# A change to a kernel

A Trainium2 kernel in Tile. Each change is traced through the code before it is run; then its result is given, and at the end why.

## The inputs

From the reference program:

~~~python
D_MODEL = 1024
BATCH = 1
SEQ = 1024
DEPTH = 1
CHUNK = 64
D_MIX = D_MODEL
EPS = 1e-6
GM_WIDTH = D_MIX // 4
GM_HEADS = 4
GM_HEAD_DIM = GM_WIDTH // GM_HEADS
GM_BLOCK = 128
CV_WIDTH = D_MIX // 4
CV_KERNEL = 31
DN_WIDTH = D_MIX // 2
DN_HEAD_DIM = 128
DN_HEADS = DN_WIDTH // DN_HEAD_DIM
DN_CONV = 4
D_FF = -(-8 * D_MODEL // (3 * 256)) * 256
SPLIT_SIZES = (GM_WIDTH, GM_WIDTH, CV_WIDTH, CV_WIDTH,
               DN_WIDTH, DN_WIDTH, DN_WIDTH, DN_WIDTH, DN_HEADS, DN_HEADS)
D_PROJ = 2 * GM_WIDTH + 2 * CV_WIDTH + 4 * DN_WIDTH + 2 * DN_HEADS
kernel_name = "hybrid_gmlp_conv_deltanet_block"
_first_inputs = setup_inputs
_narrow_inputs = setup_inputs
~~~

The reference program's inputs, by name, type and shape:

~~~text
x: float32 [1, 1024, 1024]
mix_norm_g: float32 [1, 1024]
w_in: float32 [1, 1024, 3080]
gm_ln_g: float32 [1, 256]
gm_ln_b: float32 [1, 256]
gm_ws: float32 [1, 4, 128, 128]
gm_bs: float32 [1, 4, 128]
cv_dw_w: float32 [1, 31, 256]
cv_dw_b: float32 [1, 256]
cv_ln_g: float32 [1, 256]
cv_ln_b: float32 [1, 256]
dn_conv_w: float32 [1, 4, 1536]
dn_a_log: float32 [1, 4]
dn_dt_bias: float32 [1, 4]
dn_norm_g: float32 [1, 128]
w_out: float32 [1, 1024, 1024]
ffn_norm_g: float32 [1, 1024]
w_gate: float32 [1, 1024, 2816]
w_up: float32 [1, 1024, 2816]
w_down: float32 [1, 2816, 1024]
final_norm_g: float32 [1024]
~~~

## The kernel

This version passes the check below. Parts that the changes do not touch are left out, as marked.

~~~python
from contextlib import ExitStack
import concourse.bass as bass
import concourse.tile as tile
from concourse import mybir
from concourse.masks import make_identity, make_upper_triangular
from concourse._compat import with_exitstack
F32 = mybir.dt.float32
F32R = mybir.dt.float32r
BF16 = mybir.dt.bfloat16
AF = mybir.ActivationFunctionType
ALU = mybir.AluOpType
PSUM = bass.MemoryType.PSUM
DRAM = bass.MemoryType.DRAM
P = 128
T = 1024
D = 1024
H = 512
KT = 8
NC = 8
NH = 4
WARM = 8
EPS = 1e-6
NEG = -1e30
FT = 22
GROUP = 8
LAST = 16
V_MIXG, V_FFNG, V_FING = 0, 8, 16
V_DWB, V_LNG, V_LNB, V_NG, V_BS = 24, 26, 28, 30, 31
V_CONV, V_DW = 35, 83
V_ALL = 145
@with_exitstack
def tile_kernel(ctx: ExitStack, tc: tile.TileContext, xT, wt, wub, wv, wout, wg, wu, wd, wdl,
                vecs, rows, wsT, out):
    nc = tc.nc
    PE, ACT, DVE, POOL = nc.tensor, nc.scalar, nc.vector, nc.gpsimd
    const = ctx.enter_context(tc.tile_pool(name="const", bufs=1))
    wp = ctx.enter_context(tc.tile_pool(name="wp", bufs=3))
    kqp = ctx.enter_context(tc.tile_pool(name="kqp", bufs=4))
    c4p = ctx.enter_context(tc.tile_pool(name="c4p", bufs=4))
    dp = ctx.enter_context(tc.tile_pool(name="dp", bufs=50))
    cvp = ctx.enter_context(tc.tile_pool(name="cvp", bufs=3))
    fp = ctx.enter_context(tc.tile_pool(name="fp", bufs=3))
    sp = ctx.enter_context(tc.tile_pool(name="sp", bufs=2))
    dram = ctx.enter_context(tc.tile_pool(name="dram", bufs=1, space=DRAM))
    pmm = ctx.enter_context(tc.tile_pool(name="pmm", bufs=4, space=PSUM))
    paux = ctx.enter_context(tc.tile_pool(name="paux", bufs=3, space=PSUM))
    pmisc = ctx.enter_context(tc.tile_pool(name="pmisc", bufs=1, space=PSUM))
    def dt(name, dtype=F32):
        return dp.tile([P, H], dtype, tag="d", name=name)
    def d3(name, dtype=F32):
        return dp.tile([P, NH, P], dtype, tag="d", name=name)
    def ft(name):
        return fp.tile([P, H], F32, tag="f", name=name)
    def c4(name, shape):
        return c4p.tile(shape, F32, tag="c4", name=name)
    def mm_ps(name):
        return pmm.tile([P, H], F32, tag="mm", name=name)
    def aux3(name):
        return paux.tile([P, NH, P], F32, tag="aux", name=name)
    def aux(name):
        return paux.tile([P, H], F32, tag="aux", name=name)
    def misc3(name):
        return pmisc.tile([P, NH, P], F32, tag="misc", name=name)
    def misc(name):
        return pmisc.tile([P, H], F32, tag="misc", name=name)
    def f32(ap):
        return ap.bitcast(F32)
    def split(src, name):
        hi, lo = dt(f"{name}_h", F32R), dt(f"{name}_l", F32R)
        ACT.copy(hi, src)
        DVE.tensor_tensor(lo, src, f32(hi), op=ALU.subtract)
        return hi, lo
    vec = const.tile([P, V_ALL], F32, name="vec")
# ... lines 74 to 76 left out
    ident = const.tile([P, P], F32, name="ident")
    packs = [dt(f"pack{i}") for i in range(2)]
    npack = 0
    def small(n=1):
        nonlocal npack
        if npack % 16 + n > 16:
            npack += 16 - npack % 16
        t, o = packs[npack // 16], (npack % 16) * 32
        npack += n
        v = t[:, o:o + 32 * n]
        return v.rearrange("p (c h) -> p c h", h=32 * n // NC)
    make_identity(nc, ident)
    make_upper_triangular(nc, tri, val=1.0, diag=True)
    ones = const.tile([P, P], F32, name="ones")
    DVE.memset(ones, 1.0)
    ps = misc("clock")
    for i in range(WARM):
        PE.matmul(ps[:, 0:P], lhsT=ones, rhs=ones, start=True, stop=True)
    epsc = const.tile([P, 1], F32, name="epsc")
    DVE.memset(epsc, EPS)
    ACT.copy(const.tile([P, 1], F32, name="first"), epsc)
    xh, xl = [[None, None] for _ in range(KT)], [[None, None] for _ in range(KT)]
    WH = 528
    def split_w(raw, name):
        n = raw.shape[1]
        hi, lo = (wp.tile([P, WH], F32R, tag=g, name=f"{name}_{g[0]}", bufs=6)[:, 0:n] for g in ("hi", "lo"))
        ACT.copy(hi, raw)
        DVE.tensor_tensor(lo, raw, f32(hi), op=ALU.subtract)
        return hi, lo
    def load_raw(src, name, n=1024):
        raw = wp.tile([P, 1024], F32, tag="raw", name=f"{name}_r", bufs=2)
        nc.sync.dma_start(raw[:, 0:n], src)
        return raw
    def load_w(src, name):
        raw = load_raw(src, name)
        return [split_w(raw[:, i * H:(i + 1) * H], f"{name}{i}") for i in range(2)]
    def cols(w, part, c):
        return w[c // H][part][:, c % H:c % H + P]
    PASSES = ((0, 0), (0, 1), (1, 0))
    NS = 3
    w0 = [[[wp.tile([P, WH], F32R, tag=g, name=f"w0{h}{i}_{g[0]}", bufs=6)[:, 0:H] for g in ("hi", "lo")]
           for i in range(2)] for h in range(NS)]
    w0t = [kqp.tile([P, 2, 1024], F32, tag="kq", name=f"w0r{i}") for i in range(2)]
    w0r = [w0t[h // 2][:, h % 2] for h in range(NS)]
    ps0 = [[(mm_ps if h < 2 else aux)(f"pk{h}{hf}") for hf in range(2)] for h in range(NS)]
    for kt in range(KT):
        raw = c4(f"xraw{kt}", [P, T])
# ... lines 124 to 137 left out
        for hf in range(2):
# ... lines 139 to 144 left out
        sqk = cvp.tile([P, T], F32, tag="cv", name=f"sqx{kt}")
# ... lines 146 to 150 left out
    def k_outer(kt):
        for h in range(NS):
            for a, b in PASSES:
                for hf in range(2):
                    PE.matmul(ps0[h][hf], lhsT=cols(w0[h], a, kt * P), rhs=(xh, xl)[b][kt][hf],
                              start=(kt == 0 and a + b == 0), stop=(kt == KT - 1 and a == 1))
# ... lines 157 to 159 left out
    rowc = const.tile([P, 8], F32, name="rowc")
    r = const.tile([P, NC], F32, name="r")
    rbc = [dt(f"rbc{i}") for i in range(2)]
    def token_sums(parts, w, name):
        ps = misc(f"ss{name}")
        for j, t in enumerate(parts):
            for i in range(w // P):
                PE.matmul(ps[:, i:i + 1], lhsT=t[:, i * P:(i + 1) * P], rhs=ones[:, 0:1], start=(i + j == 0),
                          stop=(j == len(parts) - 1), skip_group_check=True)
        return ps
    rt = const.tile([P, NC], F32, name="rt")
    ACT.activation(rt, token_sums([sqx], T, "x")[:, 0:NC], AF.Sqrt, bias=epsc, scale=1.0 / D)
    DVE.reciprocal(r, rt)
    for hf in range(2):
        ps = (misc3, aux3)[hf](f"rb{hf}")
# ... lines 175 to 182 left out
    def proj(wtile, name):
        ps = [mm_ps(f"{name}_{hf}") for hf in range(2)]
        for kt in range(KT):
            for a, b in PASSES:
                for hf in range(2):
                    proj.last = PE.matmul(ps[hf], lhsT=cols(wtile, a, kt * P), rhs=(xh, xl)[b][kt][hf],
                                          start=(kt == 0 and a + b == 0), stop=(kt == KT - 1 and a == 1))
        return ps
    def conv4_in(ps, name):
        pre = c4(f"pre{name}", [P, T + 4])
        POOL.memset(pre[:, 0:4], 0.0)
        for hf in range(2):
            DVE.tensor_tensor(pre[:, 4 + hf * H:4 + (hf + 1) * H], ps[hf], rbc[hf], op=ALU.mult)
        return pre
    def conv4(pre, ct, name):
        acc = c4(f"acc{name}", [P, T])
        w = lambda m: vec[:, V_CONV + 4 * ct + m:V_CONV + 4 * ct + m + 1]
        DVE.tensor_scalar(acc, pre[:, 1:1 + T], w(0), None, op0=ALU.mult)
        for m in range(1, 4):
            DVE.scalar_tensor_tensor(acc, pre[:, 1 + m:1 + m + T], w(m), acc, op0=ALU.mult, op1=ALU.add)
        return acc
    def cv_in(j, pg, pa):
        y = cvp.tile([P, T + 30], F32, tag="cv", name=f"cy{j}")
        POOL.memset(y[:, 0:30], 0.0)
        for hf in range(2):
            hs = slice(hf * H, (hf + 1) * H)
            g = ft(f"cg{j}{hf}")
            DVE.tensor_tensor(g, pg[hf], rbc[hf], op=ALU.mult)
            ACT.activation(g, g, AF.Sigmoid)
            DVE.tensor_tensor(g, g, rbc[hf], op=ALU.mult)
            DVE.tensor_tensor(y[:, 30 + hf * H:30 + (hf + 1) * H], pa[hf], g, op=ALU.mult)
        return y
    kh = [kqp.tile([P, NH, H], F32, tag="kq", name=f"k{i}") for i in range(2)]
    qh = [kqp.tile([P, NH, H], F32, tag="kq", name=f"q{i}") for i in range(2)]
    sums = [small(), small()]
    KTd = dram.tile([NC, P, NH, P], F32, name="KTd")
    def qk_head(pre, h, which):
        dst = (qh, kh)[which]
        acc = conv4(pre, 4 * which + h, f"{which}{h}")
        for hf in range(2):
# ... lines 223 to 226 left out
            for i in range(NH):
                junk = sp.tile([P, P], BF16, name="junk")
# ... lines 229 to 237 left out
    Md = dram.tile([P, NC * NH, P], F32, name="Md")
# ... lines 239 to 244 left out
    UGd = dram.tile([2, P, NH, 256], F32, name="UGd")
    wparts = [split_w(load_raw(wub[i], f"wub{i}", WH)[:, 0:WH], f"wub{i}") for i in range(4)]
    for c in range(NC):
        hf, i = divmod(c, NH)
        ps = mm_ps(f"pu{c}")
# ... lines 250 to 266 left out
    DVE.tensor_scalar(s1, e, 2.0, None, op0=ALU.add)
    DVE.reciprocal(s1, s1)
    DVE.tensor_tensor(s1, s1, e, op=ALU.mult)
    s2 = small()
    DVE.tensor_tensor(s2, s1, s1, op=ALU.mult)
# ... lines 272 to 275 left out
    DVE.scalar_tensor_tensor(pl, pl, 1.0, s1, op0=ALU.add, op1=ALU.mult)
    DVE.tensor_scalar(z, z, 0.0, None, op0=ALU.max)
    DVE.scalar_tensor_tensor(pl, pl, 2.0, z, op0=ALU.mult, op1=ALU.add)
    ea = const.tile([P, NH], F32, name="ea")
# ... lines 280 to 284 left out
    DVE.tensor_scalar(beta, beta, 1.0, None, op0=ALU.add)
    DVE.reciprocal(beta, beta)
    ssk = small()
    DVE.tensor_scalar(ssk, sums[1], EPS, None, op0=ALU.add)
    bk = small()
    DVE.reciprocal(bk, ssk)
    DVE.tensor_tensor(bk, bk, beta, op=ALU.mult)
# ... lines 292 to 296 left out
    gps = paux.tile([P, 2, NC, NH], F32, tag="aux", name="gps")
# ... lines 298 to 311 left out
    Gd = dram.tile([NC * NH, P], F32, name="Gd")
    grow = paux.tile([NC * NH, P], F32, tag="aux", name="grow")
# ... lines 314 to 318 left out
    LTd = dram.tile([P, NC * NH, P], F32, name="LTd")
    QKd = dram.tile([NC, P, NH, P], F32, name="QKd")
    VSd = dram.tile([NC, P, NH, P], F32, name="VSd")
    def blocks_of(t, b):
        bs = slice(32 * b, 32 * b + 32)
        return t[bs, :, bs].rearrange("j u i -> u j i")
    DTs = []
    for c in range(NC):
        DT = d3(f"DT{c}")
        nc.sync.dma_start(DT, Gd[c * NH:(c + 1) * NH].rearrange("(o h) i -> o h i", o=1).to_broadcast([P, NH, P]))
        POOL.affine_select(out=DT, in_=DT, compare_op=ALU.is_ge, fill=NEG, base=0,
                           pattern=[[0, NH], [1, P]], channel_multiplier=-1)
# ... lines 331 to 335 left out
    for c in range(NC):
        hf, i = divmod(c, NH)
        cs = slice(i * P, (i + 1) * P)
        us = slice(c * NH, (c + 1) * NH)
        DT = DTs[c]
# ... lines 341 to 348 left out
        POOL.tensor_tensor(lt, lt, DT, op=ALU.mult)
        nc.sync.dma_start(LTd[:, us], lt)
    blk = c4("blk", [P, 32, 32])
# ... lines 352 to 370 left out
        hf, i = divmod(c, NH)
# ... lines 372 to 375 left out
        DVE.tensor_tensor(DTs[c], pq, DTs[c], op=ALU.mult)
        nc.sync.dma_start(QKd[c], DTs[c])
    for h in range(NH):
        ps = proj(load_w(wt[12 + h], f"wv_{h}"), f"pv_{h}")
        acc = conv4(conv4_in(ps, f"v{h}"), 8 + h, f"v{h}")
        ACT.activation(acc, acc, AF.Silu)
        for hf in range(2):
            pt = aux3(f"vt{h}{hf}")
            for i in range(NH):
                c = hf * NH + i
                PE.transpose(pt[:, i], acc[:, c * P:(c + 1) * P], ident)
            t = d3(f"vs{h}{hf}")
            DVE.tensor_tensor(t, pt, sk[:, hf * NH:(hf + 1) * NH, h:h + 1].to_broadcast([P, NH, P]), op=ALU.mult)
            nc.sync.dma_start(VSd[hf * NH:(hf + 1) * NH, :, h].rearrange("c p v -> p c v"), t)
    def prep(c):
        hf, i = divmod(c, NH)
# ... lines 392 to 405 left out
        W = sp.tile([P, NH, 64], F32, tag="W", name="W")[:, :, 0:32]
        for k in up:
            ACT.copy(W[k], pw[k, :, 0:32])
        pm = aux3(f"pm{c}")
        for h in range(NH):
# ... lines 411 to 421 left out
        W2 = sp.tile([P, NH, 64], F32, tag="W", name="W2")
        ACT.copy(W2[64:128], pw[64:128, :, 0:64])
        pm = aux3(f"pm2{c}")
        for h in range(NH):
# ... lines 426 to 430 left out
    def yc_out(hf):
        yc[hf] = kqp.tile([P, NH, H], F32, tag="kq", name=f"yc{hf}")
        for h in range(NH):
            ps = aux3(f"yc{h}{hf}")
            for i2 in range(NH):
                PE.transpose(ps[:, i2], qh[hf][:, h, i2 * P:(i2 + 1) * P], ident)
            ACT.activation(yc[hf][:, h], ps.rearrange("p a b -> p (a b)"), AF.Copy, scale=vec[:, V_NG:V_NG + 1])
    so = small()
    rr = small()
    S = None
    ready = prep(0)
    for c in range(NC):
        hf, i = divmod(c, NH)
# ... lines 444 to 460 left out
        if c < NC - 1:
# ... lines 462 to 464 left out
            S = d3(f"Sn{c}")
            if c == 0:
                DVE.tensor_copy(S, pS)
            else:
                for h in range(NH):
                    DVE.scalar_tensor_tensor(S[:, h], So[:, h], egl[:, c, h:h + 1], pS[:, h],
# ... lines 471 to 481 left out
        if c > 0:
            DVE.tensor_tensor(o, po, o, op=ALU.add)
        else:
            ACT.copy(o, po)
        for h in range(NH):
            junk = sp.tile([P, P], BF16, name="junk")
# ... lines 488 to 496 left out
        if c == NH:
            yc_out(0)
            sg1 = kqp.tile([P, NH, H], F32, tag="kq", name="sg1")
    pg = proj(load_w(wt[3], "wcg1"), "pcg1")
    ycv.append(cv_in(1, pg, proj(load_w(wt[1], "wca1"), "pca1")))
    yab = dram.tile([2, 2, P, H], F32, name="yab")
    def rstd_of(dst, mvt, name):
        t = const.tile([P, NC], F32, name=f"sd{name}")
        ACT.activation(t, mvt[:, :, 1], AF.Sqrt, bias=epsc)
        DVE.reciprocal(dst, t)
    wsm = fp.tile([P, NH, P], F32, tag="f", name="wsm")
    nc.sync.dma_start(wsm, wsT)
    for h in range(NH):
        POOL.affine_select(out=wsm[:, h], in_=wsm[:, h], compare_op=ALU.is_ge, fill=0.0, base=0,
                           pattern=[[1, P]], channel_multiplier=-1)
    wparts = [w for i in range(2) for w in load_w(wv[i], f"wv{i}")]
    ug = [c4(f"ugr{i}", [P, NH, 256]) for i in range(2)]
    for hf in range(2):
        nc.sync.dma_start(ug[hf], UGd[hf])
    vg = [c4(f"vg{i}", [P, NH, 256]) for i in range(2)]
    mv = const.tile([P, NC, 2], F32, name="mv")
    for c in range(NC):
        hf, i = divmod(c, NH)
        ps = mm_ps(f"pv{c}")
        for kt in range(KT):
            hi, lo = wparts[kt // 2]
            o = (kt % 2) * 256
            for a, b in ((xh, hi), (xl, hi), (xh, lo)):
                PE.matmul(ps[:, 0:256], lhsT=a[kt][hf][:, i * P:(i + 1) * P], rhs=b[:, o:o + 256],
                          start=(kt == 0 and a is xh and b is hi), stop=(kt == KT - 1 and b is lo))
        ACT.activation(vg[hf][:, i], ps[:, 0:256], AF.Gelu, scale=r[:, c:c + 1])
        st = sp.tile([P, 6], F32, name="st")
        DVE.bn_stats(st, vg[hf][:, i])
        DVE.bn_aggr(mv[:, c], st)
    def gating():
        gr = const.tile([P, NC], F32, name="gr")
        rstd_of(gr, mv, "g")
        for c in range(NC):
            hf, i = divmod(c, NH)
            DVE.tensor_scalar(vg[hf][:, i], vg[hf][:, i], mv[:, c, 0:1], gr[:, c:c + 1],
                              op0=ALU.subtract, op1=ALU.mult)
        for hf in range(2):
            POOL.tensor_tensor(vg[hf], vg[hf], rowb[:, None, 0:256].to_broadcast([P, NH, 256]), op=ALU.mult)
# ... lines 540 to 549 left out
        for kt in range(2):
            for hf in range(2):
# ... lines 552 to 554 left out
                y = ft(f"yat{kt}{hf}")
                ACT.copy(y, ps.rearrange("p a b -> p (a b)"))
                nc.sync.dma_start(yab[kt, hf], y)
    for h in range(NH):
        ps = proj(load_w(wt[16 + h], f"wg_{h}"), f"pg_{h}")
        for hf in range(2):
            t = sg1[:, h] if hf else ft(f"sg{h}")
            DVE.tensor_tensor(t, ps[hf], rbc[hf], op=ALU.mult)
            ACT.activation(t, t, AF.Silu)
# ... lines 564 to 569 left out
    mvc = const.tile([P, NC, 2], F32, name="mvc")
    cr = const.tile([P, NC], F32, name="cr")
    sdc = const.tile([P, NC], F32, name="sdc")
    ca = [cvp.tile([P, T], F32, tag="cv", name=f"ca{j}") for j in range(2)]
    for j in range(2):
        for hf in range(2):
# ... lines 576 to 581 left out
    def conv_out(hf):
        cc = slice(hf * NH, (hf + 1) * NH)
        ytk = c4(f"ytk{hf}", [P, NH, 256])
        for i2 in range(2):
            ps = misc3(f"cvt{hf}{i2}")
            for i in range(2):
                c = hf * NH + 2 * i2 + i
                for j in range(2):
                    PE.transpose(ps[:, 2 * i + j], ca[j][:, c * P:(c + 1) * P], ident)
            ACT.copy(ytk[:, 2 * i2:2 * i2 + 2], ps.rearrange("p (a b) c -> p a (b c)", a=2))
            for i in range(2 * i2, 2 * i2 + 2):
                st = sp.tile([P, 6], F32, name="st")
# ... lines 594 to 597 left out
        for i in range(NH):
            c = hf * NH + i
            DVE.tensor_scalar(ytk[:, i], ytk[:, i], mvc[:, c, 0:1], cr[:, c:c + 1], op0=ALU.subtract, op1=ALU.mult)
        ys = []
        for j in range(2):
# ... lines 603 to 612 left out
    X1d = dram.tile([KT, 2, P, H], F32, name="X1d")
    HB = KT // 2
    def block(tiles):
        return [t[:, i] for t in tiles for i in range(t.shape[1])]
    def split_b(blk, k, src):
        ACT.copy(blk[0][k], src)
        DVE.tensor_tensor(blk[1][k], src, f32(blk[0][k]), op=ALU.subtract)
    def mix_in(hf):
        for kt in range(2):
            t = c4(f"ya{kt}{hf}", [P, H])
            nc.sync.dma_start(t, yab[kt, hf])
            mix[hf][kt] = split(t, f"mya{kt}{hf}")
        for h in range(NH):
            if hf == 1:
                POOL.tensor_tensor(yc[1][:, h], yc[1][:, h], sg1[:, h], op=ALU.mult)
            mix[hf][4 + h] = split(yc[hf][:, h], f"myc{h}{hf}")
    def mix_conv(hf):
        for kt, y in enumerate(conv_out(hf)):
            mix[hf][2 + kt] = split(y, f"myb{kt}{hf}")
    def out_mm(ps, n, hf, wtile, kts):
        for kt in kts:
            for a, b in PASSES:
                out_mm.last = PE.matmul(ps, lhsT=cols(wtile, a, kt * P), rhs=mix[hf][kt][b],
                                        start=(kt == 0 and a + b == 0), stop=(kt == 3 and a == 1))
    def token_scale(ps, w, name):
        n = w // P
        t = sp.tile([P, NH], F32, tag="ts", name=f"ts{name}")[:, 0:n]
        ACT.activation(t, ps[:, 0:n], AF.Sqrt, bias=epsc, scale=1.0 / D)
        DVE.reciprocal(t, t)
        rb = misc(f"rw{name}")
        for i in range(n):
            PE.matmul(rb[:, i * P:(i + 1) * P], lhsT=t[:, i:i + 1].to_broadcast([P, P]), rhs=ident,
                      start=(i == 0), stop=True, skip_group_check=True)
        return rb
    def warm(t):
        j = sp.tile([P, 1], F32, tag="warm", name="warm")
        ACT.activation(j, t[:, 0:1], AF.Sqrt)
    def scale(hf, n):
        t = x1[hf][n]
        DVE.scalar_tensor_tensor(t, t, vec[:, V_FFNG + n:V_FFNG + n + 1], rh[hf], op0=ALU.mult, op1=ALU.mult)
    def block_h2(n0, src):
        bt = [block([kqp.tile([P, HB, H], F32R, tag="kq", name=f"b{n0}{i}")]) for i in range(2)]
        for k in range(HB):
            scale(0, n0 + k)
            split_b(bt, k, src[n0 + k])
        return bt
    b0, b1 = x1
    sq, rh = {}, {}
    mix_in(0)
    mix_conv(0)
    for hf in range(2):
        acc = ft(f"sqa{hf}")
        n = 0
        for grp in ((3, 1, 1, 1, 1, 1) if hf == 0 else (1,) * KT):
            ns = range(n, n + grp)
            pss = [mm_ps(f"po{hf}{m}") for m in ns]
# ... lines 669 to 671 left out
            for ps, m, wtile in zip(pss, ns, wts):
                out_mm(ps, m, hf, wtile, (2, 3))
            if hf == 1 and n == 1:
                with tc.issue_after(out_mm.last.ins):
                    rh[0] = token_scale(token_sums(sq[0], H, "x0"), H, "x0")
                B11, B21 = (block_h2(n0, b0) for n0 in (0, HB))
            for ps, m in zip(pss, ns):
                dst = x1[hf][m] = dt(f"x1{hf}{m}")
                xr = ft(f"xr{hf}{m}")
                nc.sync.dma_start(xr, xT[m, :, hf * H:(hf + 1) * H])
                DVE.tensor_tensor(dst, ps, xr, op=ALU.add)
                nc.sync.dma_start(X1d[m, hf], dst)
                if m == 0:
                    ACT.activation(acc, dst, AF.Square)
                    warm(acc)
                else:
                    ACT.activation(xr, dst, AF.Square)
                    if m < KT - 1 or hf == 0:
                        POOL.tensor_tensor(acc, acc, xr, op=ALU.add)
            n += grp
            if n == 3 and hf == 0:
                mix_in(1)
            if n == 6 and hf == 0:
                mix_conv(1)
        sq[hf] = (acc, xr) if hf else (acc,)
    def product(ps, w, blk, first, last):
        for k in range(HB):
            for a, b in PASSES:
                PE.matmul(ps, lhsT=w[a][:, k * P:(k + 1) * P], rhs=blk[b][k], start=(first and k == 0 and a + b == 0),
                          stop=(last and k == HB - 1 and a == 1), skip_group_check=True)
    class Matrix:
        def __init__(self, src, f, name, blk):
            self.src, self.f, self.name, self.blk, self.row = src, f, name, blk, {}
        def load(self, i):
            self.row[i] = load_raw(self.src[self.f + i], f"{self.name}{i}")
        def part(self, i, j):
            return self.row[i][:, j * H:(j + 1) * H]
        def weights12(self):
            n = self.name
            self.w1, self.w2 = split_w(self.part(0, 0), f"w1{n}"), split_w(self.part(0, 1), f"w2{n}")
        def begin(self, mid=None):
            n = self.name
            self.X, Y = mm_ps(f"X{n}"), aux(f"Y{n}")
            product(self.X, self.w1, self.blk["B11"], True, False)
            if mid:
                mid()
            self.c11 = dt(f"c11{n}")
            ACT.copy(self.c11, self.X)
            product(Y, self.w2, self.blk["B21"], True, True)
            DVE.tensor_tensor(self.c11, Y, self.c11, op=ALU.add)
        def sums(self):
            n = self.name
            a11, a12, a21, a22 = (self.part(i, j) for i in range(2) for j in range(2))
            self.s1, self.s2, self.s3 = (dt(f"s{i}{n}") for i in range(1, 4))
            POOL.tensor_tensor(self.s1, a21, a22, op=ALU.add)
            POOL.tensor_tensor(self.s2, self.s1, a11, op=ALU.subtract)
            POOL.tensor_tensor(self.s3, a11, a21, op=ALU.subtract)
        def weights65(self):
            self.w6, self.w5 = split_w(self.s2, f"w6{self.name}"), split_w(self.s1, f"w5{self.name}")
        def weights74(self):
            self.w7, self.w4 = split_w(self.s3, f"w7{self.name}"), split_w(self.part(1, 1), f"w4{self.name}")
        def weights3(self, eng=None):
            (eng or POOL).tensor_tensor(self.s2, self.part(0, 1), self.s2, op=ALU.subtract)
            self.w3 = split_w(self.s2, f"w3{self.name}")
        def weights(self):
            self.sums()
            self.weights65()
            self.weights74()
            self.weights3()
        def product5(self):
            self.Z = aux(f"Z{self.name}")
            product(self.Z, self.w5, self.blk["T1"], True, False)
        def product6(self):
            product(self.X, self.w6, self.blk["T2"], False, False)
            self.c12 = dt(f"c12{self.name}")
            ACT.copy(self.c12, self.X)
        def product7(self):
            product(self.X, self.w7, self.blk["T3"], False, False)
            self.c22 = dt(f"c22{self.name}")
            ACT.copy(self.c22, self.X)
            DVE.tensor_tensor(self.c22, self.Z, self.c22, op=ALU.add)
        def end(self):
            product(self.X, self.w4, self.blk["T4"], False, True)
            product(self.Z, self.w3, self.blk["B22"], False, True)
            DVE.tensor_tensor(self.c12, self.Z, self.c12, op=ALU.add)
        def product3(self):
            self.W = misc(f"W{self.name}")
            product(self.W, self.w3, self.blk["B22"], True, True)
        def end4(self):
            product(self.X, self.w4, self.blk["T4"], False, True)
            for ps in (self.Z, self.W):
                DVE.tensor_tensor(self.c12, ps, self.c12, op=ALU.add)
    ffn = {"B11": B11, "B21": B21}
    seq = [Matrix(src, 2 * p, f"{n}{p}", ffn) for p in range(FT // 2) for src, n in ((wg, "g"), (wu, "u"))]
    def first(m, mid=None):
        m.load(0)
        if isinstance(m, Down):
            m.load(1)
        m.weights12()
        m.begin(mid)
    def rest(m, both=False):
        for i in range(0 if both else 2 if isinstance(m, Down) else 1, 2):
            m.load(i)
        m.weights()
    def sums1():
        sq[1] = token_sums(sq[1], H, "x1")
    T1, T2, T4 = (ffn.setdefault(t, [[None] * HB for i in range(2)]) for t in ("T1", "T2", "T4"))
    def split_d(blk, k, src, name):
        blk[0][k], blk[1][k] = split(src, f"{name}{k}")
    def tiles_b22(name):
        return [block([c4p.tile([P, 2, H], F32R, tag="c4", name=f"B22{name}{i}{j}") for j in range(2)])
                for i in range(2)]
    def tiles_t3(name):
        return [block([cvp.tile([P, 2, H], F32R, tag="cv", name=f"T3h{name}{i}") for i in range(2)]),
                block([cvp.tile([P, 2, H], F32R, tag="cv", name=f"T3l{name}")])
                + [dt(f"T3l{name}{k}", F32R) for k in range(2)]]
    for m in (seq[1], seq[2], seq[3]):
        m.load(0)
        m.weights12()
    m = seq[0]
    seq[1].begin(sums1)
    rh[1] = token_scale(sq[1], H, "x1")
    for i in range(2):
        m.load(i)
    m.sums()
    m.weights12()
    for k in range(HB):
        scale(1, k)
        (POOL if k % 2 else DVE).tensor_tensor(b0[k], b1[k], b0[k], op=ALU.subtract)
        split_d(T1, k, b0[k], "T1")
    m.weights65()
    seq[2].begin()
    for k in range(HB):
        scale(1, HB + k)
        DVE.tensor_tensor(b0[k], b1[HB + k], b0[k], op=ALU.subtract)
        split_d(T2, k, b0[k], "T2")
    seq[3].begin()
    B22 = ffn["B22"] = tiles_b22("")
    for k in range(HB):
        split_b(B22, k, b1[HB + k])
    m.weights3()
    m.weights74()
    m.begin()
    T3 = ffn["T3"] = tiles_t3("")
    for k in range(HB):
        POOL.tensor_tensor(b1[k], b1[HB + k], b1[k], op=ALU.subtract)
        split_b(T3, k, b1[k])
    m.product5()
    m.product6()
    m.product3()
    for k in range(HB):
        POOL.tensor_tensor(b0[HB + k], b0[HB + k], b0[k], op=ALU.subtract)
        split_d(T4, k, b0[HB + k], "T4")
    ff = {}
    FFd = dram.tile([FT, 2, P, H], F32, name="FFd")
    def gate_out(g):
        for t in (g.c11, g.c22, g.c12):
            ACT.activation(t, t, AF.Silu)
        g.c21 = dt(f"c21{g.name}")
        ACT.activation(g.c21, g.X, AF.Silu)
    def up_out(g, u):
        f = g.f
        DVE.tensor_tensor(g.c21, u.X, g.c21, op=ALU.mult)
        for a, b in ((g.c11, u.c11), (g.c22, u.c22), (g.c12, u.c12)):
            DVE.tensor_tensor(a, a, b, op=ALU.mult)
        for i, hf, t in ((0, 0, g.c11), (1, 1, g.c22), (1, 0, g.c21), (0, 1, g.c12)):
            nc.sync.dma_start(FFd[f + i, hf], t)
    class Down(Matrix):
        def load(self, j):
            self.row[j] = load_raw(self.src[j, self.f // 2], f"{self.name}{j}")
        def part(self, i, j):
            return self.row[j][:, i * H:(i + 1) * H]
        def acc(self, i, hf):
            t = dt(f"xa{self.name}{i}{hf}")
            nc.sync.dma_start(t, X1d[self.f + i, hf])
            return t
        def put(self, i, hf, t):
            nc.sync.dma_start(X1d[self.f + i, hf], t)
        def begin(self, mid=None):
            n = self.name
            self.X, Y = mm_ps(f"X{n}"), aux(f"Y{n}")
            self.x11, self.x12 = self.acc(0, 0), self.acc(0, 1)
            product(self.X, self.w1, self.blk["B11"], True, False)
            c = dt(f"c11{n}")
            ACT.copy(c, self.X)
            product(Y, self.w2, self.blk["B21"], True, True)
            DVE.tensor_tensor(self.x11, Y, self.x11, op=ALU.add)
            POOL.tensor_tensor(self.x11, self.x11, c, op=ALU.add)
            self.put(0, 0, self.x11)
        def product6(self):
            product(self.X, self.w6, self.blk["T2"], False, False)
            DVE.tensor_tensor(self.x12, self.X, self.x12, op=ALU.add)
        def product7(self):
            product(self.X, self.w7, self.blk["T3"], False, False)
            self.x22, self.x21 = self.acc(1, 1), self.acc(1, 0)
            c = dt(f"c22{self.name}")
            ACT.copy(c, self.X)
            DVE.tensor_tensor(self.x22, self.Z, self.x22, op=ALU.add)
            POOL.tensor_tensor(self.x22, self.x22, c, op=ALU.add)
            self.put(1, 1, self.x22)
        def end(self):
            product(self.X, self.w4, self.blk["T4"], False, True)
            DVE.tensor_tensor(self.x21, self.X, self.x21, op=ALU.add)
            self.put(1, 0, self.x21)
            product(self.Z, self.w3, self.blk["B22"], False, True)
            DVE.tensor_tensor(self.x12, self.Z, self.x12, op=ALU.add)
            self.put(0, 1, self.x12)
    class Group:
        def __init__(self, gi):
            self.gi, self.blk, self.raw = gi, {}, [[None] * GROUP for hf in range(2)]
        def load(self, k):
            for hf in range(2):
                t = self.raw[hf][k] = dt(f"fr{self.gi}{k}{hf}")
                nc.sync.dma_start(t, FFd[GROUP * self.gi + k, hf])
        def first_rows(self, n):
            src = self.raw[0][n * HB:(n + 1) * HB]
            bt = self.blk[("B11", "B21")[n]] = [
                block([kqp.tile([P, HB, H], F32R, tag="kq", name=f"fb{self.gi}{n}{i}")]) for i in range(2)]
            for k in range(HB):
                split_b(bt, k, src[k])
        def t1(self):
            b0, b1 = self.raw
            T = self.blk["T1"] = [[None] * HB for i in range(2)]
            for k in range(HB):
                (POOL if k % 2 else DVE).tensor_tensor(b0[k], b1[k], b0[k], op=ALU.subtract)
                split_d(T, k, b0[k], f"fT1{self.gi}")
        def t2(self):
            b0, b1 = self.raw
            T = self.blk["T2"] = [[None] * HB for i in range(2)]
            for k in range(HB):
                (POOL if k % 2 else DVE).tensor_tensor(b0[k], b1[HB + k], b0[k], op=ALU.subtract)
                split_d(T, k, b0[k], f"fT2{self.gi}")
        def t3(self):
            b0, b1 = self.raw
            T = self.blk["T3"] = tiles_t3(f"f{self.gi}")
            B = self.blk["B22"] = tiles_b22(f"f{self.gi}")
            for k in range(HB):
                POOL.tensor_tensor(b1[k], b1[HB + k], b1[k], op=ALU.subtract)
                split_b(T, k, b1[k])
            for k in range(HB):
                split_b(B, k, b1[HB + k])
        def t4(self):
            b0, b1 = self.raw
            T = self.blk["T4"] = [[None] * HB for i in range(2)]
            for k in range(HB):
                POOL.tensor_tensor(b0[HB + k], b0[HB + k], b0[k], op=ALU.subtract)
                split_d(T, k, b0[HB + k], f"fT4{self.gi}")
    groups = [Group(gi) for gi in range(LAST // GROUP)]
    opener = {}
    for gr in groups:
        opener[len(seq)] = gr
        seq += [Down(wd[2 * gr.gi:2 * gr.gi + 2], n, f"d{gr.gi}{n}", gr.blk) for n in range(0, KT, 2)]
    raws = {}
    def load_late(f, hf):
        raws[f, hf] = dt(f"fr{f}{hf}")
        nc.sync.dma_start(raws[f, hf], FFd[f, hf])
    def split_late(f, hf):
        ff[f, hf] = split(raws[f, hf], f"ff{f}{hf}")
    def down(ps, terms, hf, first=True, last=True, cs=slice(0, H)):
        for i, (wtile, c, f) in enumerate(terms):
            for a, b in PASSES:
                PE.matmul(ps[:, 0:cs.stop - cs.start], lhsT=cols(wtile, a, c), rhs=ff[f, hf][b][:, cs],
                          start=(first and i + a + b == 0), stop=(last and i == len(terms) - 1 and a == 1),
                          skip_group_check=True)
    def group_terms(n, wtile):
        return [(wtile, (n % 2) * H + k * P, LAST + k) for k in range(4)]
    xf = {}
    def last_tiles():
        for hf in range(2):
            for i in range(2):
                t = kqp.tile([P, HB, H], F32, tag="kq", name=f"xf{hf}{i}")
                for k in range(HB):
                    xf[HB * i + k, hf] = t[:, k]
        for n in range(KT):
            for hf in range(2):
                nc.sync.dma_start(xf[n, hf], X1d[n, hf])
    def open_late(n):
        ps = mm_ps(f"pdl{n}0")
        down(ps, group_terms(n, wlate[n & 6]), 0, last=False)
        return ps
    for i, m in enumerate(seq):
        nxt = seq[i + 1] if i + 1 < len(seq) else None
        new = opener.get(i + 1)
        if nxt is None:
            for k in range(6):
                load_late(LAST + k, 0)
        elif i + 4 in opener or i + 3 in opener:
            gr = opener.get(i + 4) or opener.get(i + 3)
            for k in range(HB):
                gr.load(k + (0 if i + 4 in opener else HB))
        if i > 0:
            m.product6()
            if new:
                new.first_rows(0)
            m.product5()
            if new:
                new.first_rows(1)
        m.product7()
        if new:
            new.t1()
        if nxt is None:
            for k in range(4):
                split_late(LAST + k, 0)
            wlate = {n: load_w(wd[LAST // 4, n // 2], f"wd{n}") for n in (0, 2)}
            opened = [open_late(0)]
        elif i >= 3:
            first(nxt)
        if new:
            new.t2()
        if nxt is not None:
            rest(nxt, i < 3)
        if 0 < i < 3:
            m.product3()
        if i < 3:
            m.end4()
        else:
            m.end()
        if new:
            new.t3()
            new.t4()
        if i < FT:
            if i % 2 == 0:
                gate_out(m)
                g = m
            else:
                up_out(g, m)
    last_tiles()
    for k in range(6):
        load_late(LAST + k, 1)
    for k in (4, 5):
        split_late(LAST + k, 0)
    for k in range(6):
        split_late(LAST + k, 1)
    opened += [open_late(n) for n in (1, 2, 3)]
    def load_d(src, name):
        raw = load_raw(src, name)
        return [split(raw[:, j * H:(j + 1) * H], f"{name}{j}") for j in range(2)]
    wl = load_d(wdl[0], "wdl0")
    wlate[4] = load_w(wd[LAST // 4, 2], "wd4")
    wl = wl + load_d(wdl[1], "wdl1")
    wlate[6] = load_d(wd[LAST // 4, 3], "wd6")
    def finish(c0, c1, sums):
        hf, w = c0 // H, c1 - c0
        cs = slice(c0 - hf * H, c1 - hf * H)
        rb = token_scale(token_sums(sums, w, f"f{c0}"), w, f"f{c0}")
        if c0 != H:
            rs = ft(f"rs{c0}")
            ACT.copy(rs[:, 0:w], rb[:, 0:w])
        yield
        for n in range(0, KT, 2):
            t = dp.tile([P, 2, w], F32, tag="d", name=f"out{n}{c0}") if w == 256 else None
            for i in range(2):
                o, x, g = t[:, i] if w == 256 else dt(f"out{n + i}{c0}"), xf[n + i, hf][:, cs], vec[:, V_FING + n + i:V_FING + n + i + 1]
                if n + i in (0, 2, 4) and c0 != H:
                    ACT.activation(x, x, AF.Copy, scale=g)
                    POOL.tensor_tensor(o, x, rs[:, 0:w], op=ALU.mult)
                else:
                    DVE.scalar_tensor_tensor(o, x, g, rb[:, 0:w], op0=ALU.mult, op1=ALU.mult)
                if w != 256:
# ... lines 1031 to 1035 left out
    for c0, c1 in ((0, H), (H, H + H // 2), (H + H // 2, T)):
        hf, w = c0 // H, c1 - c0
        cs = slice(c0 - hf * H, c1 - hf * H)
        acc = dt(f"sqf{c0}")
        apart = KT - 2 if c1 == T else KT
        parts = [acc]
        for j, n in enumerate(range(KT)):
            terms = [(wl, n * 2 * P + k * P, LAST + 4 + k) for k in range(2)]
            if n < 4 and c0 == 0:
                ps = opened[n]
                down(ps, terms, hf, first=False)
            else:
                ps = mm_ps(f"pdl{n}{c0}")
                down(ps, group_terms(n, wlate[n & 6]) + terms, hf, cs=cs)
            dst = xf[n, hf][:, cs]
            added = DVE.tensor_tensor(dst, ps[:, 0:w], dst, op=ALU.add).ins
            if j == 0:
                ACT.activation(acc[:, 0:w], dst, AF.Square)
                if c0 == 0:
                    warm(acc)
            else:
                t = dt(f"sqt{n}{c0}")
                ACT.activation(t[:, 0:w], dst, AF.Square)
                if j < apart:
                    POOL.tensor_tensor(acc[:, 0:w], acc[:, 0:w], t[:, 0:w], op=ALU.add)
                else:
                    parts.append(t)
            if j >= 1:
                next(pend, None)
        with tc.issue_after(added):
            for _ in pend:
                pass
        pend = finish(c0, c1, parts)
    for _ in pend:
        pass
def _layout(np, i):
    def c(a):
        return np.ascontiguousarray(a)
    def tiles(w):
        k, n = w.shape
        return c(w.reshape(k // P, P, n // P, P).transpose(2, 1, 0, 3)).reshape(n // P, P, k)
    def col(a):
        return c(a.reshape(-1, P).T)
    x = i["x"][0]
    w = i["w_in"][0]
    ub = np.concatenate([w[:, 0:256], w[:, 3072:3080]], axis=1).reshape(KT, P, 264).transpose(1, 0, 2)
    wub = c(ub.reshape(P, 4, 2 * 264).transpose(1, 0, 2))
    wv = c(w[:, 256:512].reshape(2, 4, P, 256).transpose(0, 2, 1, 3)).reshape(2, P, 1024)
    d = i["w_down"][0]
    d5 = d[0:20 * P].reshape(5, 4, P, 4, 2, P)
    wd = c(d5.transpose(0, 3, 2, 4, 1, 5)).reshape(5, 4, P, 1024)
    dl = d[20 * P:].reshape(2, P, 2, 4, P)
    wdl = c(dl.transpose(2, 1, 3, 0, 4)).reshape(2, P, 1024)
# ... lines 1089 to 1094 left out
    return {
        "xT": c(x.T).reshape(KT, P, T),
        "wt": tiles(w[:, 512:3072]), "wub": wub, "wv": wv, "wout": tiles(i["w_out"][0]),
        "wg": tiles(i["w_gate"][0]), "wu": tiles(i["w_up"][0]), "wd": wd, "wdl": wdl,
        "vecs": c(vecs), "rows": c(rows), "wsT": c(i["gm_ws"][0].transpose(2, 0, 1)),
    }
def kernel(**inputs):
# ... lines 1102 to 1105 left out
    from concourse.bass_utils import run_bass_kernel_spmd as _run
    nc = _bacc.Bacc("TRN2", target_bir_lowering=False, num_devices=1)
    arrays, args = {}, []
    for name, a in _layout(_np, {k: _np.asarray(v) for k, v in inputs.items()}).items():
        arrays[f"in_{name}_dram"] = a
        args.append(nc.dram_tensor(f"in_{name}_dram", a.shape, _mybir.dt.from_np(a.dtype), kind="ExternalInput").ap())
    args.append(nc.dram_tensor("out_0_dram", (D, T), F32, kind="ExternalOutput").ap())
# ... lines 1113 to 1117 left out
~~~

## The check

Each version is built for the chip and then run in the instruction-level simulator with its race detector on. The run must end, and the outputs must be finite and agree with the reference within bounds. A version can fail by a data race, a semaphore race, a deadlock, NaN or inf, wrong values, a read of memory that it has not written, or a refusal by the build. The simulator fills memory that was never written with NaN and refuses most reads of bytes that still belong to an earlier tile. Tile gives a tile its slot at its first write; tiles of one tag take their slots in the order in which the code first writes them, while other ready work may be reordered; a deadlock over slots is found when the kernel is built.

## Change 1, to the kernel above

~~~diff
--- before.py
+++ after.py
@@ -703,7 +703,7 @@
         def __init__(self, src, f, name, blk):
             self.src, self.f, self.name, self.blk, self.row = src, f, name, blk, {}
         def load(self, i):
-            self.row[i] = load_raw(self.src[self.f + i], f"{self.name}{i}")
+            self.row[i] = load_raw(self.src[self.f[i]], f"{self.name}{i}")
         def part(self, i, j):
             return self.row[i][:, j * H:(j + 1) * H]
         def weights12(self):
@@ -762,7 +762,10 @@
             for ps in (self.Z, self.W):
                 DVE.tensor_tensor(self.c12, ps, self.c12, op=ALU.add)
     ffn = {"B11": B11, "B21": B21}
-    seq = [Matrix(src, 2 * p, f"{n}{p}", ffn) for p in range(FT // 2) for src, n in ((wg, "g"), (wu, "u"))]
+    pairs = [(GROUP * (p // HB) + p % HB + HB * i) if p < LAST // 2 else 2 * p + i
+             for p in range(FT // 2) for i in range(2)]
+    seq = [Matrix(src, pairs[2 * p:2 * p + 2], f"{n}{p}", ffn)
+           for p in range(FT // 2) for src, n in ((wg, "g"), (wu, "u"))]
     def first(m, mid=None):
         m.load(0)
         if isinstance(m, Down):
@@ -823,108 +826,98 @@
         POOL.tensor_tensor(b0[HB + k], b0[HB + k], b0[k], op=ALU.subtract)
         split_d(T4, k, b0[HB + k], "T4")
     ff = {}
-    FFd = dram.tile([FT, 2, P, H], F32, name="FFd")
+    PARTS = ("B11", "B21", "T2", "T1", "T3", "T4", "B22")
+    FFd = dram.tile([LAST // 2, len(PARTS), P, H], F32, name="FFd")
+    FLd = dram.tile([FT - LAST, 2, P, H], F32, name="FLd")
     def gate_out(g):
         for t in (g.c11, g.c22, g.c12):
             ACT.activation(t, t, AF.Silu)
         g.c21 = dt(f"c21{g.name}")
         ACT.activation(g.c21, g.X, AF.Silu)
-    def up_out(g, u):
-        f = g.f
+    def up_out(g, u, p):
         DVE.tensor_tensor(g.c21, u.X, g.c21, op=ALU.mult)
-        for a, b in ((g.c11, u.c11), (g.c22, u.c22), (g.c12, u.c12)):
+        for a, b in ((g.c11, u.c11), (g.c12, u.c12), (g.c22, u.c22)):
             DVE.tensor_tensor(a, a, b, op=ALU.mult)
-        for i, hf, t in ((0, 0, g.c11), (1, 1, g.c22), (1, 0, g.c21), (0, 1, g.c12)):
-            nc.sync.dma_start(FFd[f + i, hf], t)
+        if p >= LAST // 2:
+            for i, hf, t in ((0, 0, g.c11), (0, 1, g.c12), (1, 1, g.c22), (1, 0, g.c21)):
+                nc.sync.dma_start(FLd[g.f[i] - LAST, hf], t)
+            return
+        t1, t2, t4 = (dt(f"T{i}{p}") for i in (1, 2, 4))
+        DVE.tensor_tensor(t1, g.c12, g.c11, op=ALU.subtract)
+        DVE.tensor_tensor(t2, g.c22, t1, op=ALU.subtract)
+        DVE.tensor_tensor(g.c12, g.c22, g.c12, op=ALU.subtract)
+        DVE.tensor_tensor(t4, g.c21, t2, op=ALU.subtract)
+        for i, t in enumerate((g.c11, g.c21, t2, t1, g.c12, t4, g.c22)):
+            nc.sync.dma_start(FFd[p, i], t)
     class Down(Matrix):
         def load(self, j):
-            self.row[j] = load_raw(self.src[j, self.f // 2], f"{self.name}{j}")
+            self.row[j] = load_raw(self.src[j, self.f[0] // 2], f"{self.name}{j}")
         def part(self, i, j):
             return self.row[j][:, i * H:(i + 1) * H]
         def acc(self, i, hf):
-            t = dt(f"xa{self.name}{i}{hf}")
-            nc.sync.dma_start(t, X1d[self.f + i, hf])
-            return t
-        def put(self, i, hf, t):
-            nc.sync.dma_start(X1d[self.f + i, hf], t)
+            t = self.x[i, hf] = dt(f"xa{self.name}{i}{hf}")
+            nc.sync.dma_start(t, X1d[self.f[i], hf])
+        def put(self, i, hf):
+            if self is not seq[-1]:
+                nc.sync.dma_start(X1d[self.f[i], hf], self.x[i, hf])
+        def add(self, i, hf, ps, last=False):
+            x = self.x[i, hf]
+            DVE.tensor_tensor(x, ps, x, op=ALU.add)
+            if last:
+                self.put(i, hf)
         def begin(self, mid=None):
-            n = self.name
+            n, self.x = self.name, {}
             self.X, Y = mm_ps(f"X{n}"), aux(f"Y{n}")
-            self.x11, self.x12 = self.acc(0, 0), self.acc(0, 1)
+            self.acc(0, 0)
             product(self.X, self.w1, self.blk["B11"], True, False)
-            c = dt(f"c11{n}")
-            ACT.copy(c, self.X)
+            self.add(0, 0, self.X)
             product(Y, self.w2, self.blk["B21"], True, True)
-            DVE.tensor_tensor(self.x11, Y, self.x11, op=ALU.add)
-            POOL.tensor_tensor(self.x11, self.x11, c, op=ALU.add)
-            self.put(0, 0, self.x11)
+            self.add(0, 0, Y, True)
         def product6(self):
+            self.acc(0, 1)
             product(self.X, self.w6, self.blk["T2"], False, False)
-            DVE.tensor_tensor(self.x12, self.X, self.x12, op=ALU.add)
+            self.add(0, 1, self.X)
         def product7(self):
+            for i in range(2):
+                self.acc(1, 1 - i)
             product(self.X, self.w7, self.blk["T3"], False, False)
-            self.x22, self.x21 = self.acc(1, 1), self.acc(1, 0)
-            c = dt(f"c22{self.name}")
-            ACT.copy(c, self.X)
-            DVE.tensor_tensor(self.x22, self.Z, self.x22, op=ALU.add)
-            POOL.tensor_tensor(self.x22, self.x22, c, op=ALU.add)
-            self.put(1, 1, self.x22)
+            self.add(1, 1, self.X)
+            self.add(1, 1, self.Z, True)
         def end(self):
             product(self.X, self.w4, self.blk["T4"], False, True)
-            DVE.tensor_tensor(self.x21, self.X, self.x21, op=ALU.add)
-            self.put(1, 0, self.x21)
+            self.add(1, 0, self.X, True)
             product(self.Z, self.w3, self.blk["B22"], False, True)
-            DVE.tensor_tensor(self.x12, self.Z, self.x12, op=ALU.add)
-            self.put(0, 1, self.x12)
+            self.add(0, 1, self.Z, True)
     class Group:
         def __init__(self, gi):
-            self.gi, self.blk, self.raw = gi, {}, [[None] * GROUP for hf in range(2)]
-        def load(self, k):
-            for hf in range(2):
-                t = self.raw[hf][k] = dt(f"fr{self.gi}{k}{hf}")
-                nc.sync.dma_start(t, FFd[GROUP * self.gi + k, hf])
-        def first_rows(self, n):
-            src = self.raw[0][n * HB:(n + 1) * HB]
-            bt = self.blk[("B11", "B21")[n]] = [
-                block([kqp.tile([P, HB, H], F32R, tag="kq", name=f"fb{self.gi}{n}{i}")]) for i in range(2)]
+            self.gi, self.blk, self.raw = gi, {}, {}
+        def load(self, *parts):
+            for n in parts:
+                self.raw[n] = [dt(f"fr{n}{self.gi}{k}") for k in range(HB)]
+                for k, t in enumerate(self.raw[n]):
+                    nc.sync.dma_start(t, FFd[HB * self.gi + k, PARTS.index(n)])
+        def split(self, n):
+            name = f"{n}f{self.gi}"
+            if n in ("B11", "B21"):
+                bt = [block([kqp.tile([P, HB, H], F32R, tag="kq", name=f"{name}{i}")]) for i in range(2)]
+            elif n == "B22":
+                bt = tiles_b22(name)
+            elif n == "T3":
+                bt = tiles_t3(name)
+            else:
+                bt = [[dt(f"{name}{i}{k}", F32R) for k in range(HB)] for i in range(2)]
+            self.blk[n] = bt
             for k in range(HB):
-                split_b(bt, k, src[k])
-        def t1(self):
-            b0, b1 = self.raw
-            T = self.blk["T1"] = [[None] * HB for i in range(2)]
-            for k in range(HB):
-                (POOL if k % 2 else DVE).tensor_tensor(b0[k], b1[k], b0[k], op=ALU.subtract)
-                split_d(T, k, b0[k], f"fT1{self.gi}")
-        def t2(self):
-            b0, b1 = self.raw
-            T = self.blk["T2"] = [[None] * HB for i in range(2)]
-            for k in range(HB):
-                (POOL if k % 2 else DVE).tensor_tensor(b0[k], b1[HB + k], b0[k], op=ALU.subtract)
-                split_d(T, k, b0[k], f"fT2{self.gi}")
-        def t3(self):
-            b0, b1 = self.raw
-            T = self.blk["T3"] = tiles_t3(f"f{self.gi}")
-            B = self.blk["B22"] = tiles_b22(f"f{self.gi}")
-            for k in range(HB):
-                POOL.tensor_tensor(b1[k], b1[HB + k], b1[k], op=ALU.subtract)
-                split_b(T, k, b1[k])
-            for k in range(HB):
-                split_b(B, k, b1[HB + k])
-        def t4(self):
-            b0, b1 = self.raw
-            T = self.blk["T4"] = [[None] * HB for i in range(2)]
-            for k in range(HB):
-                POOL.tensor_tensor(b0[HB + k], b0[HB + k], b0[k], op=ALU.subtract)
-                split_d(T, k, b0[HB + k], f"fT4{self.gi}")
+                split_b(bt, k, self.raw[n][k])
     groups = [Group(gi) for gi in range(LAST // GROUP)]
     opener = {}
     for gr in groups:
         opener[len(seq)] = gr
-        seq += [Down(wd[2 * gr.gi:2 * gr.gi + 2], n, f"d{gr.gi}{n}", gr.blk) for n in range(0, KT, 2)]
+        seq += [Down(wd[2 * gr.gi:2 * gr.gi + 2], (n, n + 1), f"d{gr.gi}{n}", gr.blk) for n in range(0, KT, 2)]
     raws = {}
     def load_late(f, hf):
         raws[f, hf] = dt(f"fr{f}{hf}")
-        nc.sync.dma_start(raws[f, hf], FFd[f, hf])
+        nc.sync.dma_start(raws[f, hf], FLd[f - LAST, hf])
     def split_late(f, hf):
         ff[f, hf] = split(raws[f, hf], f"ff{f}{hf}")
     def down(ps, terms, hf, first=True, last=True, cs=slice(0, H)):
@@ -944,40 +937,48 @@
                     xf[HB * i + k, hf] = t[:, k]
         for n in range(KT):
             for hf in range(2):
-                nc.sync.dma_start(xf[n, hf], X1d[n, hf])
+                if n < KT - 2:
+                    nc.sync.dma_start(xf[n, hf], X1d[n, hf])
     def open_late(n):
         ps = mm_ps(f"pdl{n}0")
         down(ps, group_terms(n, wlate[n & 6]), 0, last=False)
         return ps
+    ahead = set()
+    def early(m):
+        first(m)
+        ahead.add(m)
     for i, m in enumerate(seq):
         nxt = seq[i + 1] if i + 1 < len(seq) else None
-        new = opener.get(i + 1)
+        new, coming = opener.get(i + 1), opener.get(i + 3)
+        if coming:
+            coming.load("B11", "B21")
+        if new:
+            new.load("T2", "T1")
         if nxt is None:
-            for k in range(6):
-                load_late(LAST + k, 0)
-        elif i + 4 in opener or i + 3 in opener:
-            gr = opener.get(i + 4) or opener.get(i + 3)
-            for k in range(HB):
-                gr.load(k + (0 if i + 4 in opener else HB))
+            last_tiles()
         if i > 0:
             m.product6()
             if new:
-                new.first_rows(0)
+                new.split("B11")
             m.product5()
             if new:
-                new.first_rows(1)
+                new.split("B21")
         m.product7()
-        if new:
-            new.t1()
         if nxt is None:
             for k in range(4):
                 split_late(LAST + k, 0)
             wlate = {n: load_w(wd[LAST // 4, n // 2], f"wd{n}") for n in (0, 2)}
             opened = [open_late(0)]
         elif i >= 3:
-            first(nxt)
+            if new:
+                early(seq[i + 2])
+                early(seq[i + 3])
+            if nxt not in ahead:
+                first(nxt)
         if new:
-            new.t2()
+            new.split("T2")
+            new.split("T1")
+            new.load("T3", "T4", "B22")
         if nxt is not None:
             rest(nxt, i < 3)
         if 0 < i < 3:
@@ -987,15 +988,19 @@
         else:
             m.end()
         if new:
-            new.t3()
-            new.t4()
+            for n in ("T3", "T4", "B22"):
+                new.split(n)
         if i < FT:
             if i % 2 == 0:
                 gate_out(m)
                 g = m
             else:
-                up_out(g, m)
-    last_tiles()
+                up_out(g, m, i // 2)
+        elif nxt is not None and i + 4 >= len(seq):
+            for k in (0, 1) if i + 4 == len(seq) else (2, 3) if i + 3 == len(seq) else (4, 5):
+                load_late(LAST + k, 0)
+    for (n, hf), t in seq[-1].x.items():
+        xf[KT - 2 + n, hf] = t
     for k in range(6):
         load_late(LAST + k, 1)
     for k in (4, 5):
~~~

### Trace

1. The hunks, in order.
 - `Matrix.load` indexes `self.f[i]`. `seq` takes row pairs from `pairs`.
 - `FFd` becomes [8, 7, P, H], holding seven parts per pair; `FLd` is [6, 2, P, H] for the late rows. `up_out(g, u, p)` forms T1, T2, T3 and T4 in "d" tiles before storing.
 - `Down` keeps its accumulators in `self.x` and adds straight from PSUM with DVE. `put` skips `seq[-1]`.
 - `Group` has `load(*parts)` and `split(n)`: tags "d", "kq", "c4", "cv".
 - `load_late` reads `FLd`. `last_tiles` skips rows 6 and 7 and moves to the start of the last trip; `xf` for those rows comes from `seq[-1].x`.
 - The main loop gains `early`, which runs `first` of `seq[i+2]` and `seq[i+3]` ahead of `first(nxt)`: tags "raw" (2 slots), "hi"/"lo" (6 each), "mm" (4), "aux" (3), "d" (50).

2. Is the pairing right? For p=0 `8*0 + 0 + 4*i` gives 0, 4. For p=3 it gives 3, 7; for p=4, 8, 12; for p=7, 11, 15. For p=8 the else branch gives 16, 17, and for p=10, 20, 21. Rows 0..21 each appear once. A group needs B11 rows 8gi+k and B21 rows 8gi+4+k, k=0..3, and pair p=4gi+k holds exactly these two. Group reads `FFd[HB * self.gi + k, ...]`, which is p.

3. Are the seven parts the ones the old code formed? c11 is B11, c12 is (f0, hf 1) = B12, c21 = B21, c22 = B22. The old t1 gives B12-B11, t2 gives B22-T1, t3 gives B22-B12, and t4 gives B21-T2 (b0[k] held T2 by then). New: `t1 = c12 - c11`, `t2 = c22 - t1`, c12 becomes c22-c12, `t4 = c21 - t2`. The tuple (c11, c21, t2, t1, c12, t4, c22) matches `PARTS` = B11, B21, T2, T1, T3, T4, B22. t1 reads c12 before c12 is overwritten. The values agree.

4. Are the new DVE operands legal? `self.add` reads one PSUM tensor and one SBUF tensor and writes SBUF, so there is only one PSUM input. X is read by `add(0, 0, self.X)` before product6 accumulates onto it; Tile orders same-bank accesses of two engines. `product(..., False, False)` continues the sum, as the deleted version did.

5. Late rows: len(seq) = 22 + 8 = 30. The elif runs at i=26, 27, 28 and loads late rows (0,1), (2,3), (4,5). `split_late` of 0..3 comes at i=29, so every key exists. `FLd` rows 0..5 are written by p=8, 9, 10, at i=17, 19, 21. `last_tiles` at i=29 reads X1d rows 0..5, whose last puts come from seq[26..28] in code order before it. Rows 6 and 7 come from `seq[-1].x`, which has all four keys after `product7`. Nothing is read unwritten.

6. PSUM at i=21 (opener key 22): X21 is live until `end` and `up_out`. `early(seq[23])`, `early(seq[24])`, `first(seq[22])` take X23, X24, X22. That makes four, with bufs=4. The next "mm" tile is X25 at i=24, after X21 is released. "aux": Z21 plus short-lived Ys, within 3. These banks suffice.

7. Now the "raw" tag, `bufs=2` in `load_raw`. What does `first` hold for a Down? `m.load(0)`, then `if isinstance(m, Down): m.load(1)`: two raw tiles, both slots. `weights12` reads part(0,0) and part(0,1). Are the tiles finished with at that point? `rest` has `range(0 if both else 2 if isinstance(m, Down) else 1, 2)`, which is range(2, 2) for a Down. It reloads nothing and calls `m.weights()`. `sums` reads all four parts, `weights74` reads part(1,1), and `weights3` reads part(0,1). Both raw tiles therefore live from `first(m)` until `rest(m)`.

8. Trace i=21 with that lifetime.
 - Before: seq[21]'s rows were last read in `rest` at i=20, so both slots come free.
 - `early(seq[23])`: raw 23.0 and 23.1 take slots 0 and 1.
 - `early(seq[24])`: raw 24.0 and 24.1 need both slots.
 - `first(seq[22])`: raw 22.0 and 22.1 need them again.
 - `rest(seq[22])` at i=21, `rest(seq[23])` at i=22, `rest(seq[24])` at i=23.
 The last reader of raw 23.1 is `weights3` of seq[23], one trip later; raw 23.0's last reader is `sums` of seq[23].

9. Could the scheduler pull `rest(seq[23])` forward, since other ready work may be reordered? Its `sums` first-writes s1, s2, s3 in tag "d". In code order those come after the s1..s3 of seq[22], which are computed from raw 22.0 and 22.1. Those loads stand behind raw 24.0 and 24.1 in tag "raw". So raw 24.0 waits for raw 23.0's release, which waits for s1 of 23, which must follow s1 of 22, which waits for raw 22, which must follow raw 24.0. That is a cycle.

10. Is there a way around through the weight tiles alone? Raw 23.1 is released only after `split_w(self.part(1, 1), ...)` for w4 of 23. It first-writes "hi" and "lo" tiles that come after w1 and w2 of 24 in those tags. w2 of 24 reads part(0,1) of 24, which is raw 24.1, needing the slot of 23.1 (or that of 23.0, already claimed by 24.0). A second cycle closes independently of "d". More "d" slots would not matter.

11. Did the deleted loop have this? There `first(nxt)` was followed in the same trip by `rest(nxt)`, so a Down's two raw tiles were released before the next Down's `first`. Only `early` breaks this, and it breaks it again at i=25 with seq[27], seq[28], seq[26].

12. Other places, briefly. "kq": B11 and B21 of a group use four tiles; the previous blocks' last reader is the `begin` call of seq[21] (at i=25, of seq[25]), already in the code. `last_tiles` at i=29 comes after `begin` of seq[29]. B11/B21 are also bound before `early`, since `new.split("B11")` and `new.split("B21")` precede it. No failure arises there.

13. Weighing: data flow, indices and PSUM counts hold. The two-slot "raw" tag does not: three Downs' `first` are issued before any of their `rest`, each holding two tiles. This is fixed by code order and tag order, so it holds on every schedule, and it would be met while the kernel is built, before any value exists. The forecast is a slot deadlock.

Verdict before the run: it deadlocks (chance of passing: 3 in 100).

### Result

The version deadlocked.

~~~text
DeadlockException: Deadlock detected!
Tile d040_r_8124 (needed by I-8125, InstDMACopy from kernel.py::108) is waiting for a slot of tag 'raw' of pool 'wp' (bufs=2); all of that tag's slots are held by d020_r_8081, d021_r_8083.
If the tiles on a line above must be live at the same time, raise bufs= for their tag or give some of them another tag.
  line 1118, in kernel: with _tile.TileContext(nc) as tc:
~~~

## Trying a fix

Steps 7 to 10 found it: d040_r_8124 is the first row of seq[24], and the two holders of tag 'raw' (bufs=2), d020_r_8081 and d021_r_8083, are both rows of seq[23], kept for its `rest`. Reloading both rows in `rest` lets `weights12` release them and keeps `early`.

~~~diff
--- before.py
+++ after.py
@@ -981,5 +981,5 @@
             new.load("T3", "T4", "B22")
         if nxt is not None:
-            rest(nxt, i < 3)
+            rest(nxt, i < 3 or nxt in ahead)
         if 0 < i < 3:
             m.product3()
~~~

With both=True, each early Down's first pair of rows dies after w1 and w2, and `rest` fetches a fresh pair in its own trip; this serves i=21 and i=25 alike. No pool grows. Four X tiles fill "mm" exactly, and "d" peaks at about 49 of 50 before the B11 split, by recount. That narrow margin, and a fault the deadlock hid, are the main risks. Chance of passing: 82 in 100.

The patched version passed the check.

The run confirms that the reload in `rest` removes the deadlock, at i=21 and at i=25, since the whole kernel was built and passed; it was not run on a chip. The patch cures the fault: the early rows really end at `weights12`. It keeps `early` and gives up a single load per row, as four early Downs fetch two rows each a second time.

## Why change 1 failed

The deciding rule is the check's own: a tile takes its slot at its first write, in code order within a tag. When every slot of a tag is held by a tile whose last reader can run only after a waiting request of that tag is served, no slot comes free. Standing later in the code is not enough by itself, since ready work may be reordered; steps 9 and 10 give the dependences that hold these readers back. Before the change, no Down's `first` came between another Down's `first` and `rest`, so two slots were enough.

On a chip. The build stops while the instructions are being ordered, so no program exists and nothing reaches a chip.

The trace in hindsight. Steps 7 and 8 decided it, and steps 9 and 10 showed that reordering offers no escape. One detail of step 7 is false: `sums` does not read all four parts. It takes the slice `a12`, but no instruction there uses it, and `part(0, 1)` is read again in `weights3`. The lifetimes do not change, since `sums` reads both raw tiles through the other parts. The failing build stopped at the first group, so the repetition at i=25, named in step 11, was not reached there; the patched version covers it by the same line. Nothing rested on left-out lines.

To carry over. When a change starts a load-and-use stage several items ahead, count the slots of every tag whose tile that stage leaves for a later stage to read, and check whether the later stage reloads or reuses it.
